# A change to a kernel

A Trainium2 kernel in raw Bass. Each change is traced through the code before it is run; then its result is given, and at the end why.

## The inputs

From the reference program:

~~~python
D_MODEL = 2048
BATCH = 1
SEQ = 256
DEPTH = 1
HEAD_DIM = 128
N_ATTN_HEADS = 8
ATTN_WIDTH = N_ATTN_HEADS * HEAD_DIM
N_CONV_GROUPS = 8
CONV_CH = N_CONV_GROUPS * HEAD_DIM
MIX_WIDTH = ATTN_WIDTH + CONV_CH
IN_COLS = 3 * ATTN_WIDTH + 2 * CONV_CH
CONV_K = 31
MOBA_BLOCK = 256
MOBA_TOPK = 3
Q_CHUNK = 128
D_FF = -(-8 * D_MODEL // (3 * 256)) * 256
N_MOD = 6
RMS_EPS = 1e-6
LN_EPS = 1e-5
NEG_INF = -1e30
CTX_LEN = 256
GRID_W = 64
N_MIXERS = 3
MIXER_NA = 0
MIXER_GMLP = 1
MIXER_CONV = 2
NA_HEADS = 16
HEAD_DIM_2 = D_MODEL // NA_HEADS
WIN_H = 8
WIN_W = 16
QROWS = 2
GM_WIDTH = 2 * D_MODEL
GM_GROUPS = 16
GM_GROUP_DIM = GM_WIDTH // GM_GROUPS
GM_CHUNK = 128
FFN_DIM = 5504
EPS = 1e-6
_drawn_inputs = setup_inputs
def setup_inputs(seed=0):
    out = dict(first_inputs(seed))
    for name, value in second_inputs(seed + 1).items():
        if name != "x":
            out[name + "_2"] = value
    return out
def setup_inputs(seed=0):
    import zlib
    import numpy as np
    out = dict(_drawn_inputs(seed))
    spreads = {}
    factors = {'mix_pre_g': 8.0,
     'mix_post_g': 8.0,
     'conv_b': 5.942,
     'conv_ln_g': 8.0,
     'conv_ln_b': 8.0,
     'ffn_pre_g': 7.252,
     'ffn_post_g': 8.0,
     'norm_mix_g_2': 8.0,
     'b_ada_2': 3.362,
     'na_q_g_2': 8.0,
     'na_k_g_2': 8.0,
     'na_rpb_2': 8.0,
     'ffn_conv_b_2': 42.974,
     'norm_ffn_g_2': 8.0}
    for name, (base, spread) in spreads.items():
        noise = np.random.default_rng([zlib.crc32(name.encode()), seed]).standard_normal(out[name].shape)
        drawn = base * np.exp(spread * noise) if base else spread * noise
        out[name] = __import__('jax').numpy.asarray(drawn.astype(out[name].dtype))
    for name, factor in factors.items():
        out[name] = (out[name] * factor).astype(out[name].dtype)
    return out
~~~

## The kernel

This version passes the check below. Parts that the changes do not touch are left out, as marked.

~~~python
from contextlib import ExitStack
import concourse.bass as bass
from concourse import mybir
F32 = mybir.dt.float32
F32R = mybir.dt.float32r
ALU = mybir.AluOpType
ACT = mybir.ActivationFunctionType
AX = mybir.AxisListType.X
P = 128
D = 2048
KD = D // P
SEQ = 256
NT = SEQ // P
HD = 128
C = 512
GH = C // HD
TILE = 1024
RING = 4
CT = KD * C // TILE
H1 = 8
TAPS = 31
# ... lines 22 to 26 left out
GRID = 64
ROWS = SEQ // GRID
RPB_H, RPB_W = 15, 31
DR = 2 * ROWS - 1
LANES = 2 * GRID
NEG = -1e30
SCALE = float(HD) ** -0.5
RMS_EPS = 1e-6
LN_EPS = 1e-5
T_AG = 0
T_QKV1 = T_AG + 4 * CT
# ... lines 38 to 45 left out
UNITS = 2 * KD
def program(nc, ins, out):
    ctx = ExitStack()
    with ctx:
        names = [0]
        base = -(-nc.sbuf_base // 64) * 64
        def at(name, shape, offset, dt=F32):
            return nc.alloc_sbuf_tensor_at(name, shape, dt, offset=base + offset)
        KB = 1024
        x = at("x", [P, NT, D], 0)
        tmp = at("tmp", [P, D], 16 * KB)
# ... lines 57 to 62 left out
        junk = at("junk", [P, D], 40 * KB)
        raw = at("raw", [P, RING, TILE], 56 * KB)
        w_hi = at("w_hi", [P, RING, TILE], 72 * KB, F32R)
        w_lo = at("w_lo", [P, RING, TILE], 88 * KB, F32R)
        ada = at("ada", [P, 2, TILE], 104 * KB)
        start = [at(f"start{n}", [P, 2, TILE], a * KB) for n, a in enumerate((16, 104, 136, 144))]
        acc0 = at("acc0", [P, D], 112 * KB)
        acc1 = at("acc1", [P, D], 120 * KB)
        ff = at("ff", [P, 48, SEQ], 128 * KB)
        hc_hi = at("hc_hi", [P, KD, SEQ], 144 * KB, F32R)
        hc_lo = at("hc_lo", [P, KD, SEQ], 160 * KB, F32R)
        PADT = TAPS - 1 + SEQ
        u_pad = at("u_pad", [P, H1, PADT], 144 * KB)
        causal = at("causal", [P, NT, SEQ], 154 * KB)
        cvec = at("cvec", [P, 24 + H1 * TAPS], 156 * KB)
        mean1 = at("mean1", [P, P], 158 * KB)
        rstd_ln = at("rstd_ln", [P, SEQ], 159 * KB)
        st_vec = at("st_vec", [112, P], 128 * KB)
# ... lines 81 to 87 stand in the diff
        v_n = at("v_n", [P, 2 * NT, C], E + 12 * KB)
        p_t = at("p_t", [P, 2, C], E + 20 * KB)
        bias_t = at("bias_t", [P, 2, SEQ], E + 24 * KB)
# ... lines 91 to 97 stand in the diff
        gate_t = at("gate_t", [P, GH, SEQ], E + 12 * KB)
        f_hi = at("f_hi", [P, 2, SEQ], E + 16 * KB, F32R)
        f_lo = at("f_lo", [P, 2, SEQ], E + 18 * KB, F32R)
# ... lines 101 to 109 left out
        qg = at("qg", [P, HD], S0 + 3040)
        kg = at("kg", [P, HD], S0 + 3552)
# ... lines 112 to 115 left out
        assert base + S0 + 5024 <= nc.sbuf_usable_end
        ps = ctx.enter_context(nc.psum_tensor("ps", [P, 8, C], F32))
        table_d = nc.dram_tensor("rpb_table", (H2 * DR, GRID, LANES), F32, kind="Internal").ap()
        skew_d = nc.dram_tensor("rpb_skewed", (GRID, H2 * DR, GRID), F32, kind="Internal").ap()
        TABLE_PARTS = 8
        TABLE_ROWS = H2 * DR // TABLE_PARTS
        TABLE_DMAS = H2 + 2 * TABLE_PARTS + 1
        def sem(name):
            return ctx.enter_context(nc.semaphore(name))
        raw_landed = [sem(f"raw_landed{i}") for i in range(RING)]
        hi_ready = sem("hi_ready")
        lo_ready = sem("lo_ready")
# ... lines 128 to 135 left out
        small_landed = sem("small_landed")
# ... lines 137 to 149 left out
        xn_ready = sem("xn_ready")
        hhi_ready = sem("hhi_ready")
        hlo_ready = sem("hlo_ready")
# ... lines 153 to 159 stand in the diff
        dev_ready = sem("dev_ready")
        sq_ready = sem("sq_ready")
        sq_read = sem("sq_read")
# ... lines 163 to 188 left out
        USE2 = {"a1": 0, "q1": 1, "qkv2": 3}
        F_OUT1, F_DOWN1 = 0, KD
        F_OUT2 = F_DOWN1 + FF1 // P
# ... lines 192 to 199 stand in the diff
            return (ff[:, H1 + c, :], u_pad[:, c, tap:tap + SEQ],
                    cvec[:, 3 * H1 + c * TAPS + tap:3 * H1 + c * TAPS + tap + 1])
        def prob_of(u, nkt):
            return prob_1[:, u % 4, :] if nkt == NT else prob[:, u % 2, :]
        HALVES = 2
        HK = KD // HALVES
        BLOCKS = KD // 2
        HOPS = 2 * KD
        HTILES = 3 * HK // 2
        START_TILES = HALVES * HTILES
        EARLY_UNITS = 2 * UNITS - 7 * CT
        block = ctx.enter_context(nc.Block())
        @block.sync
        def _(sp):
            def tile_cols(T, j, w, j2, col, width=C):
                s = j % RING
                dst = raw[:, s, 0:2 * width].rearrange("p (k n) -> p k n", k=2)
                src = w.rearrange("(k p) n -> p k n", p=P)[:, 2 * j2:2 * j2 + 2, bass.ds(col, width)]
                sp.wait_ge(lo_ready, T + j + 1)
                sp.dma_start(dst, src).then_inc(raw_landed[s], 16)
            def tile_rows(T, j, w, row):
                s = j % RING
                src = w[bass.ds(row, P), j % 2 * TILE:(j % 2 + 1) * TILE]
                sp.wait_ge(lo_ready, T + j + 1)
                sp.dma_start(raw[:, s, :], src).then_inc(raw_landed[s], 16)
            def unit(w, sec, n, row, half):
                src = w[bass.ds(row, P), sec * D + half * TILE:sec * D + (half + 1) * TILE]
                sp.wait_ge(ada_used, n + 1)
                sp.dma_start(ada[:, half, :], src).then_inc(ada_landed[half], 16)
            def bias_row(n, which, b, sec):
                acc = (acc0, acc1, tmp)[which]
                sp.wait_ge(acc_clear, n)
                sp.dma_start(acc[0:1, :], b[0:1, sec * D:(sec + 1) * D]).then_inc(acc_bias[which], 16)
            w_in, w_out1, w_gate, w_up1, w_down1 = (ins[k][0] for k in ("w_in", "w_out", "w_gate", "w_up", "w_down"))
            w_qkv, w_o2, w_up2, w_down2 = (ins[k][0] for k in ("na_w_qkv_2", "na_w_o_2", "ffn_w_up_2", "ffn_w_down_2"))
            ada1, ada2 = ins["ada_w"][0], ins["w_ada_2"][0]
            b1, b2 = ins["ada_b"], ins["b_ada_2"]
            bias_row(1, 1, b1, 0)
            bias_row(2, 0, b1, 1)
            def ag_col(i, g):
                return (3 + g) * H1 * HD + C * i
            sp.wait_ge(vec_landed, 16 * 7)
            def start_tile(n):
                tile_cols(T_AG, n, w_in, n // 3, ag_col(*((0, 0), (0, 1), (1, 0))[n % 3]))
            for s in range(HALVES):
                for p_ in range(BLOCKS * s, BLOCKS * (s + 1)):
                    q = p_ % BLOCKS
                    if q == BLOCKS - 1:
                        for n in range(RING):
                            start_tile(HTILES * s + n)
                    for sec in range(2):
# ... lines 251 to 253 left out
                        src = ada1[2 * q * P:2 * (q + 1) * P, sec * D + s * TILE:sec * D + (s + 1) * TILE]
                        sp.dma_start(start[slot][:, :, :], src.rearrange("(k p) n -> p k n", p=P))\
                            .then_inc(start_landed[slot], 16)
                    if s and 1 <= q <= RING:
                        start_tile(HTILES * s - RING + q - 1)
                for n in range(RING, 2 * RING):
                    start_tile(HTILES * s + n)
            def qkv1(i, j):
                tile_cols(T_QKV1 + 3 * CT * i, j, w_in, j % CT, j // CT * H1 * HD + C * i)
            def mixer_unit(n):
                unit(ada1, 2 + n // UNITS, UNITS * 2 + n, n % UNITS // 2 * P, n % 2)
            bias_row(3, 0, b1, 2)
            bias_row(4, 1, b1, 3)
            sp.wait_ge(start_step, HALVES * HOPS)
            for n in range(EARLY_UNITS):
                mixer_unit(n)
                if n % 2:
                    start_tile(START_TILES - RING + n // 2)
            for j in range(3):
                tile_cols(T_AG, START_TILES + j, w_in, j, ag_col(1, 1))
            for n in range(CT):
                if n + 3 < CT:
                    tile_cols(T_AG, START_TILES + n + 3, w_in, n + 3, ag_col(1, 1))
                else:
                    qkv1(0, n + 3 - CT)
                mixer_unit(EARLY_UNITS + n)
            for i in range(2):
                for n in range(3 * CT):
# ... lines 282 to 288 left out
                    mixer_unit(EARLY_UNITS + CT + 3 * CT * i + n)
            def rows_pairs(T0, w, pairs, per_pair=0, sec=0, n0=0, ada_w=None, start=0):
                with sp.Fori(start, pairs) as i:
# ... lines 292 to 321 left out
            def ff1_loop(start, end, w, sec, n0):
                with sp.Fori(start, end) as i:
# ... lines 324 to 345 left out
            def qkv2(i, j):
                tile_cols(T_QKV2 + i * (3 * CT), j, w_qkv, j % CT, i * C + j // CT * D)
# ... lines 348 to 363 left out
            with sp.Fori(1, 3) as i:
# ... lines 365 to 402 left out
        def _(pool):
# ... lines 404 to 412 left out
            pool.affine_select(out=ident[:, :], in_=ident[:, :], compare_op=ALU.not_equal, fill=1.0, base=0,
                               pattern=[[-1, P]], channel_multiplier=1).then_inc(const_ready, 1)
            pool.memset(mean1[:, :], 1.0 / (H1 * HD)).then_inc(const_ready, 1)
# ... lines 416 to 438 stand in the diff
            lo_dr, lane = RPB_H // 2 - (ROWS - 1), GRID - 1 - RPB_W // 2
            for h in range(H2):
                pool.dma_start(tab[h * DR:(h + 1) * DR, lane:lane + RPB_W],
# ... lines 442 to 448 left out
            for n in range(TABLE_PARTS):
                src = bass.AP(table_d.tensor, n * TABLE_ROWS * GRID * LANES + GRID - 1,
                              [[LANES - 1, GRID], [GRID * LANES, TABLE_ROWS], [1, GRID]])
                pool.dma_start(skew_s[:, n * TABLE_ROWS:(n + 1) * TABLE_ROWS, :], src).then_inc(table_landed, 16)
# ... lines 453 to 463 left out
            def unit_bias(i, u):
                c = u % 2
                pool.wait_ge(max_ready, i * PER_GROUP + (UNITS1 + u - 1))
                for r in range(2):
                    src = skew_d[:, bass.ds(i * (GH * DR) + (u // 2 * DR + ROWS - 1 - 2 * c - r), ROWS), :]
                    pool.dma_start(bias_t[r * GRID:(r + 1) * GRID, c, :],
                                   src.rearrange("p a b -> p (a b)")).then_inc(bias_landed[c], 16)
            with pool.Fori(0, 4) as i:
# ... lines 472 to 474 left out
        def _(act):
# ... lines 476 to 480 left out
            def hi(T, j):
                s = j % RING
                act.wait_ge(raw_landed[s], T * (16 // RING) + 16 * (j // RING + 1))
                act.wait_ge(tile_used, T + j + 1)
                act.activation(w_hi[:, s, :], raw[:, s, :], ACT.Copy).then_inc(hi_ready, 1)
            def chunk_wait(T, j):
                act.wait_ge(tile_used, T + (j + RING))
            act.wait_ge(const_ready, 1)
            rows = ("c", "c_2", "c_ctx_2", "mix_pre_g", "ffn_pre_g", "norm_mix_g_2", "norm_ffn_g_2")
            for n, name in enumerate(rows):
                v = ins[name]
# ... lines 492 to 505 stand in the diff
            act.wait_ge(tr_done[1], 1)
            act.activation(cvec[:, :], ps[:, 7, 0:24 + H1 * TAPS], ACT.Copy).then_inc(tr_free[1], 1)
            act.wait_ge(tr_done[0], 2)
            act.activation(fcw[:, 0:3, :], ps[:, 6, 0:258].rearrange("p (t r) -> p t r", t=3), ACT.Copy).then_inc(tr_free[0], 1)
            act.wait_ge(tr_done[1], 2)
            act.activation(fcw[:, 3, :], ps[:, 7, 0:86], ACT.Copy).then_inc(tr_free[1], 1)
            link(act.activation(stat[:, 63:64], ones[:, 0:1], ACT.Copy))
            def row_squares(n, src, hold=None):
                if hold is not None:
                    act.wait_ge(*hold)
                act.activation(junk[:, :], src, ACT.Square, accum_out=stat[:, 32 + n % 4:33 + n % 4]).then_inc(ss_ready, 1)
                act.wait_ge(ss_ready, n + 1)
                act.activation(stat[:, 36 + n % 4:37 + n % 4], stat[:, 32 + n % 4:33 + n % 4], ACT.Sqrt,
                               scale=1.0 / D, bias=eps_rms[:, :]).then_inc(std_ready, 1)
            def modulated(n0, m_, e, idx):
                for o in range(NT):
# ... lines 522 to 526 left out
                    for k in range(4):
                        kk = 4 * e + k
                        s = act.activation(h_f[:, o, k * P:(k + 1) * P], ps[:, 6 + t, k * P:(k + 1) * P], ACT.Identity,
                                           scale=cols[:, idx, kk:kk + 1], bias=cols[:, idx + 1, kk:kk + 1])
# ... lines 531 to 541 left out
            for s in range(HALVES):
                for n in range(RING):
                    hi(T_AG, HTILES * s + n)
                for e in (2 * s, 2 * s + 1):
                    modulated(0, M["start"] + 1 + s, e, 0)
                for n in range(RING, HTILES):
                    hi(T_AG, HTILES * s + n)
            for j in range(3):
                hi(T_AG, START_TILES + j)
            def sigmoid_of_g(tiles):
                chunk_wait(T_AG, tiles)
# ... lines 553 to 575 stand in the diff
            for n in range(CT):
                if n == 4:
                    act.dma_start(post1[:, :], ins["mix_post_g"][0:1, :].to_broadcast([P, D])).then_inc(post_landed, 16)
# ... lines 579 to 585 stand in the diff
                    act.wait_ge(max_ready, U + (u + 1))
                    act.activation(prob_of(u, nkt), prob_of(u, nkt), ACT.Exp,
                                   bias=stat[:, u % 2:u % 2 + 1], accum_out=stat[:, 4 + u % 2:5 + u % 2]).then_inc(exp_ready, 1)
                def out_of(u):
                    act.wait_ge(o_done, U + (u + 1))
                    act.activation(ff[:, head(u // 2), u % 2 * P:(u % 2 + 1) * P],
                                   ps[:, 2 + u % 2, 0:P].unsqueeze(1), ACT.Copy).then_inc(o_used, 1)
                exp(0)
                for u in range(PER_GROUP):
# ... lines 595 to 597 left out
                    act.wait_ge(tr_done[u % 2], Mb + (u // 2 + 1))
                    act.activation(p_t[:, u % 2, 0:nkt * P], ps[:, 6 + u % 2, 0:nkt * P], ACT.Copy).then_inc(tr_free[u % 2], 1)
                    if u >= 1:
# ... lines 601 to 609 stand in the diff
                def evacuate(dst, b):
                    for t in range(NT):
                        s = act.activation(dst[:, t, :], ps[:, 2 * b + t, :], ACT.Copy)
                    s.then_inc(pair_free[b], 1)
                def evacuate_columns(dst, pair):
                    for b in range(2):
                        s = act.activation(dst[:, 2 * b:2 * b + 2, 0:SEQ],
                                           ps[:, 2 * pair + b, :].rearrange("p (g n) -> p g n", g=2), ACT.Copy)
                    s.then_inc(pair_free[pair], 1)
# ... lines 619 to 647 stand in the diff
                for g in range(H1):
                    act.activation(ff[:, 8 + g, :], ff[:, 8 + g, :], ACT.Silu,
                                   scale=cvec[:, H1 + g:H1 + g + 1], bias=cvec[:, 2 * H1 + g:2 * H1 + g + 1])\
                        .then_inc(silu_done, 1)
                act.wait_ge(silu_done, H1)
            def stage_hi(F, k, src):
                act.activation(f_hi[:, k % 2, :], src, ACT.Copy).then_inc(fhi_ready, 1)
            def rows_phase(T0, F0, K, after_first=lambda: None):
                def one_k(k):
                    return ff[:, bass.ds(k, 1), :].rearrange("p o n -> p (o n)")
                act.wait_ge(tile_used, T0 + RING)
                stage_hi(F0, 0, one_k(0))
                after_first()
                with act.Fori(0, K // 2 - 1) as i:
# ... lines 662 to 678 left out
            def y_squares(n, Tend):
                act.wait_ge(tile_used, Tend + RING)
# ... lines 681 to 697 left out
            act.dma_start(post2[:, :], ins["ffn_post_g"][0:1, :].to_broadcast([P, D])).then_inc(post_landed, 16)
            with act.Fori(0, NCH - 1) as i:
# ... lines 700 to 709 left out
            for t in range(NT):
                act.dma_start(ctx_n[t][:, :], ins["ctx_2"][0, t * P:(t + 1) * P, :]).then_inc(ctx_landed, 16)
# ... lines 712 to 717 left out
            def qkv2(i, following):
# ... lines 719 to 721 left out
                def squares(b, n):
# ... lines 723 to 725 left out
                    act.activation(stat[:, 16:24], stat[:, 8:16], ACT.Sqrt, scale=1.0 / HD,
                                   bias=eps_rms[:, :]).then_inc(head_std, 1)
                def transposed(dst, m_, at_):
                    for b in range(2):
                        act.wait_ge(tr_done[b], m_ + 1)
                        act.activation(dst[:, 2 * b:2 * b + 2, at_:at_ + SEQ],
                                       ps[:, 6 + b, :].rearrange("p (g n) -> p g n", g=2), ACT.Copy).then_inc(tr_free[b], 1)
# ... lines 733 to 747 left out
                for half, b in ((0, 2), (1, 0)):
                    for t in range(NT):
                        s = act.activation(v_n[:, NT * half + t, :], ps[:, 2 * b + t, :], ACT.Copy)
# ... lines 751 to 753 left out
            with act.Fori(0, 3) as i:
# ... lines 755 to 760 left out
            def middle_tap(pair, col, groups):
                for b in range(2):
                    for g in range(2 * b, min(2 * b + 2, groups)):
                        act.activation(conv_t[:, g, :], ps[:, 2 * pair + b, g % 2 * SEQ:(g % 2 + 1) * SEQ], ACT.Identity,
                                       scale=fcw[:, 1, bass.ds(col + g, 1)],
# ... lines 766 to 780 left out
            with act.Fori(0, NCH - 1) as i:
# ... lines 782 to 794 left out
        def _(dve):
# ... lines 796 to 800 left out
            def lo(T, j):
                s = j % RING
                dve.wait_ge(hi_ready, T + (j + 1))
                dve.tensor_tensor(w_lo[:, s, :], raw[:, s, :], w_hi[:, s, :].bitcast(F32), ALU.subtract).then_inc(lo_ready, 1)
            def unit(n, k, half, vec, acc, then_ctx=None):
# ... lines 806 to 808 left out
                ins_ = dve.scalar_tensor_tensor(out=a, in0=ada[:, half, :], scalar=cact[:, bass.ds(k + vec * KD, 1)],
                                                in1=a, op0=ALU.mult, op1=ALU.add)
                if then_ctx is not None:
                    a2 = then_ctx[:, half * TILE:(half + 1) * TILE]
                    ins_ = dve.scalar_tensor_tensor(out=a2, in0=ada[:, half, :], scalar=cact[:, bass.ds(k + 2 * KD, 1)],
                                                    in1=a2, op0=ALU.mult, op1=ALU.add)
# ... lines 815 to 821 left out
            def scale_cols(M_, idx, g):
                for b in range(2):
                    dve.wait_ge(tr_done[b], M_ + 1)
                    dve.scalar_tensor_tensor(out=cols[:, idx, 8 * b:8 * b + 8], in0=ps[:, 6 + b, 0:8], scalar=1.0,
                                             in1=vecs[:, g + 8 * b:g + 8 * b + 8], op0=ALU.add, op1=ALU.mult)\
                        .then_inc(tr_free[b], 1)
            def gate_rows(M_, post=None):
                for c in range(4):
                    b = c % 2
                    dve.wait_ge(tr_done[b], M_ + c // 2 + 1)
                    dst = acc0[:, c * C:(c + 1) * C]
                    if post is not None:
                        ins_ = dve.tensor_tensor(dst, ps[:, 6 + b, :], post[:, c * C:(c + 1) * C], ALU.mult)
                    else:
                        ins_ = dve.tensor_copy(dst, ps[:, 6 + b, :])
# ... lines 837 to 845 left out
            def split(n0, m_, e, hi_, lo_):
                for o in range(NT):
# ... lines 848 to 854 left out
                    dve.tensor_tensor(lo_[at_], f, hi_[at_].bitcast(F32), ALU.subtract).then_inc(hlo_ready, 1)
            def first_chunk(T, n0, m_, units, extra=lambda n: None):
                split(n0, m_, 0, h_hi, h_lo)
                for n in range(CT):
# ... lines 859 to 861 left out
                    lo(T, n + 3)
# ... lines 863 to 868 left out
            for s in range(HALVES):
                for o in range(HOPS * s, HOPS * (s + 1)):
# ... lines 871 to 873 left out
                        dve.wait_ge(start_landed[slot], 16 * (p_ // 2 + 1))
                    if o >= 2:
                        dve.wait_ge(start_step, o - 1)
# ... lines 877 to 886 stand in the diff
                dve.tensor_copy(cols[:, 1, ks], ps[:, 6, 0:HK]).then_inc(tr_free[0], 1)
                dve.wait_ge(tr_done[1], m_ + 1)
                dve.scalar_tensor_tensor(out=cols[:, 0, ks], in0=ps[:, 7, 0:HK], scalar=1.0,
                                         in1=vecs[:, 48 + HK * s:48 + HK * (s + 1)], op0=ALU.add, op1=ALU.mult)\
# ... lines 891 to 895 left out
            def conv_in(i, a, pair):
                dve.wait_ge(pair_free[1], i + 2)
                for t in range(NT):
                    s = dve.tensor_tensor(u_pad[:, i * GH + 2 * t:i * GH + 2 * t + 2, TAPS - 1:PADT],
                                          ps[:, a + t, :].rearrange("p (g n) -> p g n", g=2),
                                          nat_a[:, t, :].rearrange("p (g n) -> p g n", g=2), ALU.mult)
                s.then_inc(pair_free[pair], 1)
            def mixer_unit(n):
                unit(UNITS * 2 + n, n % UNITS // 2, n % 2, 0, (acc0, acc1)[n // UNITS])
# ... lines 905 to 912 stand in the diff
            conv_in(0, 0, 0)
            for n in range(CT):
                lo(T_AG, START_TILES + n + 3)
                mixer_unit(EARLY_UNITS + n)
            conv_in(1, 4, 2)
            def softmax(U, Mb, nkt, bias, landed, beside):
                def max_of(u):
# ... lines 920 to 929 left out
                    link(dve.scalar_tensor_tensor(out=pr[:, 0:SEQ], in0=ps[:, b, 0:SEQ], scalar=SCALE,
                                                  in1=bias[:, b, :], op0=ALU.mult, op1=ALU.add), off[0])
# ... lines 932 to 934 left out
                for u in range(PER_GROUP):
# ... lines 936 to 939 left out
                    link(dve.reciprocal(stat[:, 6 + b:7 + b], stat[:, 4 + b:5 + b]), off[0])
                    pr = prob_of(u, nkt)
                    dve.tensor_scalar(pr, pr, stat[:, 6 + b:7 + b], None, ALU.mult).then_inc(p_ready, 1)
# ... lines 943 to 949 stand in the diff
                    return
                taps_done[0] += 1
                tap, c = o // len(DVE_CONV), DVE_CONV[o % len(DVE_CONV)]
                dst, src, wv = conv_operands(c, tap)
                if tap == 0:
                    s = dve.tensor_scalar(dst, src, wv, cvec[:, c:c + 1], ALU.mult, ALU.add)
                else:
# ... lines 957 to 965 stand in the diff
                T = T_QKV1 + i * (3 * CT)
                for n in range(CT, 3 * CT):
                    if i == 1 and n == 2 * CT + 6:
                        dve.wait_ge(tr_done[0], M["ln"] + 1)
                        dve.tensor_tensor(cv, cv, ps[:, 6, 0:SEQ].unsqueeze(1).to_broadcast([P, H1, SEQ]), ALU.subtract)\
# ... lines 971 to 989 stand in the diff
            softmax(PER_GROUP, M["att1"], NT, causal, None, lambda u: None)
            def stage_lo(F, k, src):
                dve.wait_ge(fhi_ready, F + 1)
                dve.tensor_tensor(f_lo[:, k % 2, :], src, f_hi[:, k % 2, :].bitcast(F32), ALU.subtract).then_inc(flo_ready, 1)
            def rows_pair(T, F, k0, units, last=False):
                def one_k(k):
                    return ff[:, bass.ds(k, 1), :].rearrange("p o n -> p (o n)")
                lo(T, 3)
                units(0)
                stage_lo(F + 1, 1, one_k(k0 + 1))
                lo(T, 4)
                units(1)
                lo(T, 5)
# ... lines 1003 to 1005 left out
                lo(T, 6)
                units(3)
            def rows_first(F0):
                stage_lo(F0, 0, ff[:, 0, :])
# ... lines 1010 to 1014 left out
            with dve.Fori(0, KD // 2 - 1) as i:
# ... lines 1016 to 1020 left out
            def update(done, norm, n=0):
                for o in range(NT):
# ... lines 1023 to 1036 left out
                    for half in range(2):
                        xt = x[:, t, half * TILE:(half + 1) * TILE]
                        s = dve.tensor_tensor(xt, xt, scr[half][:, :], ALU.add)
# ... lines 1040 to 1045 left out
            def gate_up_1(start, end, units):
                with dve.Fori(start, end) as i:
                    T = T_FF1 + CT + i * (2 * CT)
                    for n in range(CT):
                        lo(T, n + 3)
                        units(i, n)
                    up_act(i)
                    for n in range(CT, 2 * CT):
                        lo(T, n + 3)
                        units(i, n)
            def up_act(i):
                dve.wait_ge(tile_used, T_FF1 + 2 * CT + RING + i * (2 * CT))
                dve.wait_ge(pair_free[0], i + (USE0["gate1"] + 2))
                for b in range(2):
                    s = dve.tensor_tensor(ff[:, bass.ds(i * GH + 2 * b, 2), :],
# ... lines 1061 to 1088 left out
            for n in range(CT):
                lo(T, n + 3)
# ... lines 1091 to 1094 left out
            with dve.Fori(0, 16) as i:
                rows_pair(T_DOWN1 + i * 4, F_DOWN1 + i * 2, i * 2,
                          lambda j: unit(i * 2 + (UNITS * 7 + j), i, j, 1, acc1, tmp) if j < 2 else None)
            with dve.Fori(16, FF1 // P // 2 - 1) as i:
# ... lines 1099 to 1118 left out
            def qkv2(i, following):
# ... lines 1120 to 1141 left out
                def steps_of(n0):
                    for n in range(n0, n0 + CT):
                        lo(T, n + 3)
                        u = n - CT
                        unit(i * 16 + (UNITS * 8 + u), i * 4 + u // 4, u % 2, 1, (acc0, acc1)[u // 2 % 2])
                head_norm(nat_a, 2, 0, qg)
                steps_of(CT)
                head_norm(nat_b, 0, 1, kg)
                dve.wait_ge(tr_done[1], i * 7 + (M["qkv2"] + 1))
                head_norm(nat_a, 1, 2, kg)
                steps_of(2 * CT)
                softmax(i * PER_GROUP + UNITS1, Mb + 3, 2 * NT, bias_t, i * (32 * GH),
                        lambda u: lo(T, 3 * CT + u + 3) if following else None)
                assert steps[0] - before == S
            with dve.Fori(0, 3) as i:
# ... lines 1157 to 1166 left out
            with dve.Fori(0, KD // 2 - 1) as i:
# ... lines 1168 to 1172 left out
            dve.wait_ge(tile_used, T_FF2 + RING)
# ... lines 1174 to 1181 left out
            def outer_taps(pair, done, col, groups, CV, bs=(0, 1)):
                for b in bs:
                    gs = range(2 * b, min(2 * b + 2, groups))
                    dve.wait_ge(cv_ready, CV + gs[-1] + 1)
                    for g in gs:
                        z = ps[:, 2 * pair + b, g % 2 * SEQ:(g % 2 + 1) * SEQ]
                        y = conv_t[:, g, 1:SEQ]
                        s = dve.scalar_tensor_tensor(out=y, in0=z[:, 0:SEQ - 1], scalar=fcw[:, 0, bass.ds(col + g, 1)],
                                                     in1=y, op0=ALU.mult, op1=ALU.add)
                    link(s, off[0])
                    for g in gs:
                        z = ps[:, 2 * pair + b, g % 2 * SEQ:(g % 2 + 1) * SEQ]
                        y = conv_t[:, g, 0:SEQ - 1]
                        s = dve.scalar_tensor_tensor(out=y, in0=z[:, 1:SEQ], scalar=fcw[:, 2, bass.ds(col + g, 1)],
                                                     in1=y, op0=ALU.mult, op1=ALU.add)
# ... lines 1197 to 1200 left out
                dve.tensor_copy(stat[:, 62:63], stat[:, 63:64]).then_inc(pair_free[pair], 1)
            def times_gate(i, groups):
                for b in range(2):
                    n = min(2, groups - 2 * b)
                    dve.wait_ge(sig_ready, i * 2 + (b + 1))
                    dve.tensor_tensor(ff[:, bass.ds(i * GH + 2 * b, n), :], conv_t[:, 2 * b:2 * b + n, :],
                                      gate_t[:, 2 * b:2 * b + n, :], ALU.mult).then_inc(ff_ready, 1)
            def gate_up_2(start, end, units):
                S = 4
                with dve.Fori(start, end) as i:
# ... lines 1211 to 1213 left out
                    for n in range(CT, 2 * CT):
                        lo(T, n + 3)
# ... lines 1216 to 1218 left out
                    for n in range(2 * CT, 3 * CT):
                        lo(T, n + 3)
# ... lines 1221 to 1225 left out
                    assert steps[0] - before == S
# ... lines 1227 to 1237 left out
            for n in range(CT, 2 * CT):
                lo(T, n + 3)
# ... lines 1240 to 1246 left out
            with dve.Fori(0, K // 2 - 1) as i:
                rows_pair(T_DOWN2 + i * 4, F_DOWN2 + i * 2, i * 2, none)
            i = K // 2 - 1
            lo(T_DOWN2 + 4 * i, 3)
            stage_lo(F_DOWN2 + 2 * i + 1, 1, ff[:, 2 * i + 1, :])
            lo(T_DOWN2 + 4 * i, 4)
            lo(T_DOWN2 + 4 * i, 5)
            stage_lo(F_DOWN2 + 2 * i + 2, 0, ff[:, 2 * i + 2, :])
            dve.wait_ge(tile_used, T_END + RING)
            update(3 * NT, False)
        @block.tensor
        def _(pe):
# ... lines 1259 to 1265 stand in the diff
                if not (isinstance(m_, int) and m_ == 0):
                    pe.wait_ge(tr_free[b], m_)
            def chunk_tile(T, j0, j, targets, width=C):
                s = (j0 + j) % RING
                pe.wait_ge(lo_ready, T + (j0 + j + 1 + RING))
                for (hi_, lo_, pair, use) in targets:
                    if j == 0:
                        pe.wait_ge(pair_free[pair], use + 1)
                    for kk in range(2):
                        k = 2 * j + kk
                        wh = w_hi[:, s, kk * width:(kk + 1) * width]
                        wl = w_lo[:, s, kk * width:(kk + 1) * width]
                        for t in range(NT):
                            o = ps[:, 2 * pair + t, 0:width]
# ... lines 1280 to 1289 left out
            def columns_tile(T, j0, j, pair, use, width=C):
                s = (j0 + j) % RING
                pe.wait_ge(lo_ready, T + (j0 + j + 1 + RING))
                if j == 0:
                    pe.wait_ge(pair_free[pair], use + 1)
                for kk in range(2):
                    k = 2 * j + kk
                    for g in range(width // P):
                        o = ps[:, 2 * pair + g // 2, g % 2 * SEQ:(g % 2 + 1) * SEQ]
                        a = slice(kk * width + g * P, kk * width + (g + 1) * P)
                        pe.matmul(o, w_hi[:, s, a], h_hi[:, k, :], start=(k == 0 and g % 2 == 0), stop=False)
                        pe.matmul(o, w_hi[:, s, a], h_lo[:, k, :], start=False, stop=False)
                        mm = pe.matmul(o, w_lo[:, s, a], h_hi[:, k, :], start=False,
                                       stop=(k == KD - 1 and (g % 2 == 1 or g == width // P - 1)))
                mm.then_inc(tile_used, 1)
            def columns_chunk(T, j0, pair, use, width=C):
                for j in range(CT):
                    columns_tile(T, j0, j, pair, use, width)
            def to_columns(src, m_, groups=GH):
                for b in range(2):
                    bank_free(b, m_)
                    for g in range(2 * b, min(2 * b + 2, groups)):
                        for t in range(NT):
                            mm = pe.transpose(ps[:, 6 + b, (g % 2 * NT + t) * P:(g % 2 * NT + t + 1) * P],
                                              src[:, t, g * P:(g + 1) * P], ident[:, :])
# ... lines 1315 to 1329 left out
            def scaled_rows(src, slot, m_, e, xn):
                for o in range(NT):
# ... lines 1332 to 1334 left out
                    for k in range(4):
                        kk = 4 * e + k
                        mm = pe.matmul(ps[:, 6 + t, k * P:(k + 1) * P], src(t)[:, kk * P:(kk + 1) * P],
# ... lines 1338 to 1355 left out
            pe.wait_ge(small_landed, 16 * 8)
            pe.transpose(ps[:, 7, 0:24], st_c24[:, :], ident[0:24, 0:24])
            for g in range(H1):
                mm = pe.transpose(ps[:, 7, 24 + g * TAPS:24 + (g + 1) * TAPS], st_cw[:, g * P:(g + 1) * P],
                                  ident[0:TAPS, 0:TAPS])
            mm.then_inc(tr_done[1], 1)
            bank_free(0, 1)
            for t in range(3):
                mm = pe.transpose(ps[:, 6, t * 86:(t + 1) * 86], st_fc[:, t, :], ident[0:86, 0:86])
            mm.then_inc(tr_done[0], 1)
            bank_free(1, 1)
            pe.transpose(ps[:, 7, 0:86], st_fc[:, 3, :], ident[0:86, 0:86]).then_inc(tr_done[1], 1)
            for s in range(HALVES):
                m_ = M["start"] + 3 * s
                pe.wait_ge(start_step, HOPS * (s + 1))
# ... lines 1371 to 1378 left out
                for n in range(HTILES):
# ... lines 1380 to 1382 left out
                    columns_tile(T_AG, HTILES * s + n - j, j, n % 3, 0)
            columns_chunk(T_AG, START_TILES, 1, 1)
            def attention(U, Mb, nkt, first, beside):
# ... lines 1386 to 1389 left out
                def values(u):
# ... lines 1391 to 1393 left out
                    for k in range(nkt):
                        mm = pe.matmul(ps[:, 2 + u % 2, 0:P], v_n[:, k, u // 2 * HD:(u // 2 + 1) * HD],
# ... lines 1396 to 1417 left out
            columns_chunk(T_QKV1, 0, 2, USE2["q1"])
            for i in range(2):
                T = T_QKV1 + i * (3 * CT)
# ... lines 1421 to 1427 stand in the diff
                        mm.then_inc(tr_done[0], 1)
                def qkv_written():
                    pe.wait_ge(pair_free[2], i + (USE2["q1"] + 2))
# ... lines 1431 to 1440 left out
            for g in range(H1):
                mm = pe.matmul(ps[:, 7, 0:SEQ], mean1[:, :], tmp[:, g * SEQ:(g + 1) * SEQ], start=(g == 0), stop=(g == H1 - 1))
# ... lines 1443 to 1446 left out
            def row_tile(T, k, F, first, last):
                pe.wait_ge(flo_ready, F + 1)
                for half in range(2):
                    s = (2 * k + half) % RING
                    pe.wait_ge(lo_ready, T + (half + 1 + RING))
                    for t in range(NT):
                        a = slice(t * P, (t + 1) * P)
                        for c in range(2):
                            o = ps[:, 4 * t + 2 * half + c, :]
                            wh, wl = w_hi[:, s, c * C:(c + 1) * C], w_lo[:, s, c * C:(c + 1) * C]
# ... lines 1457 to 1460 left out
            def rows_phase(T0, F0, K, m_, uses):
                for b in range(2):
                    pe.wait_ge(tr_free[b], m_)
                for p_, u in enumerate(uses):
# ... lines 1465 to 1467 left out
                with pe.Fori(1, (K - 1) // 2) as i:
# ... lines 1469 to 1477 left out
            def gate_up_1(start_, end):
                with pe.Fori(start_, end) as i:
# ... lines 1480 to 1521 left out
            with pe.Fori(0, 3) as i:
# ... lines 1523 to 1531 left out
            for start_, end in ((0, 4), (4, NCH - 2)):
                with pe.Fori(start_, end) as i:
# ... lines 1534 to 1546 left out
_INS = ["x", "c", "ada_w", "ada_b", "mix_pre_g", "mix_post_g", "w_in", "conv_w", "conv_b", "conv_ln_g", "conv_ln_b",
        "w_out", "ffn_pre_g", "ffn_post_g", "w_gate", "w_up", "w_down", "c_2", "ctx_2", "c_ctx_2", "norm_mix_g_2",
        "norm_ffn_g_2", "w_ada_2", "b_ada_2", "na_w_qkv_2", "na_q_g_2", "na_k_g_2", "na_rpb_2", "na_w_o_2",
        "ffn_w_up_2", "ffn_conv_w_2", "ffn_conv_b_2", "ffn_w_down_2"]
def kernel(**inputs):
# ... lines 1552 to 1555 left out
    arrays, ins = {}, {}
    for name in _INS:
        a = np.ascontiguousarray(inputs[name])
        arrays[f"in_{name}"] = a
        ins[name] = nc.dram_tensor(f"in_{name}", a.shape, mybir.dt.from_np(a.dtype), kind="ExternalInput").ap()
# ... lines 1561 to 1564 left out
~~~

## The check

Each version is built for the chip and then run in the instruction-level simulator with its race detector on. The run must end, and the outputs must be finite and agree with the reference within bounds. A version can fail by a data race, a semaphore race, a deadlock, NaN or inf, wrong values, a read of memory that it has not written, or a refusal by the build. The simulator fills memory that was never written with NaN and refuses most reads of bytes that still belong to an earlier tile.

## Change 1, to the kernel above

~~~diff
--- before.py
+++ after.py
@@ -81,7 +81,7 @@
         st_c24 = at("st_c24", [24, P], 128 * KB + 512)
         st_cw = at("st_cw", [TAPS, H1 * P], 129 * KB)
         st_fc = at("st_fc", [86, 4, P], 133 * KB)
-        taps = at("taps", [P, 6, SEQ], 170 * KB)
+        taps = at("taps", [P, 2, 4, SEQ], 168 * KB)
         E = 176 * KB
         q_t = at("q_t", [P, GH, SEQ], E)
         k_t = at("k_t", [P, GH, 2 * SEQ], E + 4 * KB)
@@ -91,7 +91,7 @@
         diag = at("diag", [P, 4, P], E + 24 * KB)
         ctx_n = [at("ctx_n0", [P, D], E + 8 * KB), at("ctx_n1", [P, D], E - 4 * KB)]
         scr = [at("scr0", [P, TILE], E + 4 * KB), at("scr1", [P, TILE], E + 20 * KB)]
-        post1 = at("post1", [P, D], 162 * KB)
+        post1 = at("post1", [P, D], 160 * KB)
         post2 = at("post2", [P, D], E + 8 * KB)
         sig = at("sig", [P, NT, C], E)
         conv_t = at("conv_t", [P, GH, SEQ], E + 8 * KB)
@@ -153,7 +153,7 @@
         sig_ready = sem("sig_ready")
         conv_step = sem("conv_step")
         conv_prod = sem("conv_prod")
-        conv_pool = sem("conv_pool")
+        conv_add = sem("conv_add")
         std_ready = sem("std_ready")
         head_ss = sem("head_ss")
         head_std = sem("head_std")
@@ -192,8 +192,10 @@
         F_DOWN2 = F_OUT2 + KD
         UNITS1 = 16
         PER_GROUP = 2 * GH
-        CONV_PRODUCTS = [(tap, pair) for tap in range(TAPS) for pair in range(2)] + [(tap, 2) for tap in range(TAPS)]
-        CONV_SUMS = 3 * (TAPS - 1)
+        CONV_ROUNDS = [(tap, 0, 4) for tap in range(TAPS)] + [(tap, 4, 6) for tap in range(TAPS)]
+        CONV_ADDS = 2 * (TAPS - 1)
+        def conv_rounds(step):
+            return 1 + step % 2
         DVE_CONV = (6, 7)
         DVE_CONV_OPS = len(DVE_CONV) * TAPS
         def conv_operands(c, tap):
@@ -416,23 +418,16 @@
             link(pool.memset(causal[:, :, :], 0.0))
             pool.affine_select(out=causal[:, :, :], in_=causal[:, :, :], compare_op=ALU.is_ge, fill=NEG, base=0,
                                pattern=[[P, NT], [-1, SEQ]], channel_multiplier=1).then_inc(const_ready, 1)
-            for j in range(START_TILES):
-                pool.wait_ge(hi_ready, T_AG + j + 1)
-                pool.tensor_tensor(w_lo[:, j % RING, :], raw[:, j % RING, :], w_hi[:, j % RING, :].bitcast(F32),
-                                   ALU.subtract).then_inc(lo_ready, 1)
+            for n, name in enumerate(("conv_b", "conv_ln_g", "conv_ln_b")):
+                pool.dma_start(st_c24[H1 * n:H1 * (n + 1), :], ins[name].rearrange("a (r n) -> (a r) n", n=P))\
+                    .then_inc(small_landed, 16)
+            pool.dma_start(st_cw[:, :], ins["conv_w"][0]).then_inc(small_landed, 16)
+            pool.dma_start(st_fc[:, 0:3, :], ins["ffn_conv_w_2"][0].rearrange("t (r n) -> r t n", n=P)).then_inc(small_landed, 16)
+            pool.dma_start(st_fc[:, 3, :], ins["ffn_conv_b_2"][0].rearrange("(r n) -> r n", n=P)).then_inc(small_landed, 16)
+            pool.dma_start(qg[:, :], ins["na_q_g_2"][0:1, :].to_broadcast([P, HD])).then_inc(small_landed, 16)
+            pool.dma_start(kg[:, :], ins["na_k_g_2"][0:1, :].to_broadcast([P, HD])).then_inc(small_landed, 16)
             pool.wait_ge(start_step, HALVES * HOPS)
             pool.memset(u_pad[:, :, 0:TAPS - 1], 0.0).then_inc(const_ready, 1)
-            def add_product(a, r, pair, ahead, behind):
-                dst = ff[:, H1 + 2 * pair:H1 + 2 * pair + 2, :]
-                pool.wait_ge(conv_prod, a + (ahead + 1))
-                pool.wait_ge(conv_pool, a + (3 - behind))
-                pool.tensor_tensor(dst, dst, taps[:, 2 * (r % 3):2 * (r % 3) + 2, :], ALU.add).then_inc(conv_pool, 1)
-            with pool.Fori(0, 2 * (TAPS - 1) // 6) as i:
-                for r in range(6):
-                    add_product(i * 6 + r, r, r % 2, 2, 2)
-            with pool.Fori(2 * (TAPS - 1) // 3, CONV_SUMS // 3) as i:
-                for r in range(3):
-                    add_product(i * 3 + r, r, 2, 3, 1)
             pool.wait_ge(x_ready, NT)
             link(pool.memset(tab[:, :], 0.0))
             rpb = ins["na_rpb_2"][0]
@@ -492,14 +487,6 @@
                 v = v.rearrange("(r n) -> r n", n=P) if len(v.shape) == 1 else v.rearrange("a (r n) -> (a r) n", n=P)
                 act.dma_start(st_vec[KD * n:KD * (n + 1), :], v).then_inc(vec_landed, 16)
             act.dma_start(x[:, :, :], ins["x"][0].rearrange("(t p) d -> p t d", p=P)).then_inc(x_landed, 16)
-            for n, name in enumerate(("conv_b", "conv_ln_g", "conv_ln_b")):
-                act.dma_start(st_c24[H1 * n:H1 * (n + 1), :], ins[name].rearrange("a (r n) -> (a r) n", n=P))\
-                    .then_inc(small_landed, 16)
-            act.dma_start(st_cw[:, :], ins["conv_w"][0]).then_inc(small_landed, 16)
-            act.dma_start(st_fc[:, 0:3, :], ins["ffn_conv_w_2"][0].rearrange("t (r n) -> r t n", n=P)).then_inc(small_landed, 16)
-            act.dma_start(st_fc[:, 3, :], ins["ffn_conv_b_2"][0].rearrange("(r n) -> r n", n=P)).then_inc(small_landed, 16)
-            act.dma_start(qg[:, :], ins["na_q_g_2"][0:1, :].to_broadcast([P, HD])).then_inc(small_landed, 16)
-            act.dma_start(kg[:, :], ins["na_k_g_2"][0:1, :].to_broadcast([P, HD])).then_inc(small_landed, 16)
             act.wait_ge(tr_done[0], 1)
             act.activation(cact[:, :], ps[:, 6, 0:48], ACT.Silu).then_inc(cact_ready, 1)
             act.activation(vecs[:, :], ps[:, 6, 0:112], ACT.Copy).then_inc(tr_free[0], 1)
@@ -553,23 +540,23 @@
                 for t in range(NT):
                     s = act.activation(nat_a[:, t, :], ps[:, 2 + t, :], ACT.Sigmoid)
                 s.then_inc(pair_free[1], 1)
-            products = [0, 0]
+            rounds = [0, 0]
             def conv_products(times):
                 for _ in range(times):
-                    if products[0] == len(CONV_PRODUCTS):
+                    if rounds[0] == len(CONV_ROUNDS):
                         return
-                    tap, pair = CONV_PRODUCTS[products[0]]
-                    a = products[1]
-                    products[0] += 1
-                    products[1] += tap > 0
-                    if tap and a >= 3:
-                        act.wait_ge(conv_pool, a)
-                    for c in (2 * pair, 2 * pair + 1):
+                    tap, c0, c1 = CONV_ROUNDS[rounds[0]]
+                    a = rounds[1]
+                    rounds[0] += 1
+                    rounds[1] += tap > 0
+                    if tap and a >= 2:
+                        act.wait_ge(conv_add, a - 1)
+                    for c in range(c0, c1):
                         dst, src, wv = conv_operands(c, tap)
                         if tap == 0:
                             s = act.activation(dst, src, ACT.Identity, scale=wv, bias=cvec[:, c:c + 1])
                         else:
-                            s = act.activation(taps[:, a % 3 * 2 + c % 2, :], src, ACT.Copy, scale=wv)
+                            s = act.activation(taps[:, a % 2, c - c0, :], src, ACT.Copy, scale=wv)
                     s.then_inc(conv_prod, 1)
             sigmoid_of_g(START_TILES)
             act.wait_ge(const_ready, 5)
@@ -579,7 +566,7 @@
                     act.wait_ge(pair_free[0], 2)
                 hi(T_AG, START_TILES + n + 3)
                 if n > 4:
-                    conv_products(2)
+                    conv_products(1)
             sigmoid_of_g(START_TILES + CT)
             def attention(U, Mb, nkt, head, beside):
                 def exp(u):
@@ -601,9 +588,8 @@
                         out_of(u - 1)
                 out_of(PER_GROUP - 1)
             for n in range(CT):
-                conv_products(1)
                 hi(T_QKV1, n + 3)
-                conv_products(1)
+                conv_products(conv_rounds(n))
             act.wait_ge(pair_free[2], 2)
             for i in range(2):
                 T = T_QKV1 + i * (3 * CT)
@@ -619,29 +605,27 @@
                 chunk_wait(T, CT)
                 evacuate_columns(q_t, 2)
                 for n in range(CT, 2 * CT):
-                    conv_products(1)
                     hi(T, n + 3)
-                    conv_products(1)
+                    conv_products(conv_rounds(n))
                 chunk_wait(T, 2 * CT)
                 evacuate_columns(k_t, 0)
                 for n in range(2 * CT, 3 * CT):
                     if i == 1 and n == 3 * CT - 1:
                         act.wait_ge(dev_ready, 1)
                         act.activation(tmp[:, :], ff[:, 8:16, :].rearrange("p g n -> p (g n)"), ACT.Square).then_inc(sq_ready, 1)
-                    conv_products(1)
                     hi(T, n + 3)
-                    conv_products(1)
+                    conv_products(conv_rounds(n))
                 chunk_wait(T, 3 * CT)
                 evacuate(v_n, 1)
                 def beside_first(u):
                     hi(T, 3 * CT + u + 3)
-                    conv_products(2)
+                    conv_products(conv_rounds(u))
                 if i == 0:
                     attention(0, M["att1a"], NT, lambda h: slice(h, h + 1), beside_first)
                     continue
                 act.wait_ge(tr_done[1], M["ln"] + 1)
                 act.activation(rstd_ln[:, :], ps[:, 7, 0:SEQ], ACT.Sqrt, bias=eps_ln[:, :]).then_inc(tr_free[1], 1)
-                assert products[0] == len(CONV_PRODUCTS)
+                assert rounds[0] == len(CONV_ROUNDS)
                 attention(PER_GROUP, M["att1"], NT, lambda h: slice(GH + h, GH + h + 1), lambda u: None)
             def scaled_silu():
                 act.wait_ge(ln_ready, 1)
@@ -877,10 +861,14 @@
                     a = (acc1, acc0)[sec][:, s * TILE:(s + 1) * TILE]
                     dve.scalar_tensor_tensor(out=a, in0=start[slot][:, kt, :], scalar=cact[:, k:k + 1],
                                              in1=a, op0=ALU.mult, op1=ALU.add).then_inc(start_step, 1)
+                    if s and o % 2 and 4 < o - HOPS < 5 + 2 * (HTILES - RING):
+                        lo(T_AG, RING + (o - HOPS - 5) // 2)
                 if s == 0:
                     dve.wait_ge(const_ready, 2)
                     make_diag(0, 1)
                     make_diag(1, 0)
+                for n in range(RING):
+                    lo(T_AG, HTILES * s + n)
                 m_ = M["start"] + 3 * s
                 ks = slice(HK * s, HK * (s + 1))
                 dve.wait_ge(tr_done[0], m_ + 1)
@@ -905,8 +893,8 @@
             dve.wait_ge(acc_bias[0], 32)
             dve.wait_ge(acc_bias[1], 32)
             for n in range(EARLY_UNITS):
+                lo(T_AG, START_TILES - HTILES + RING + n)
                 mixer_unit(n)
-            dve.wait_ge(lo_ready, START_TILES + RING)
             for j in range(3):
                 lo(T_AG, START_TILES + j)
             dve.wait_ge(start_step, HALVES * HOPS)
@@ -943,7 +931,22 @@
                     beside(u)
             off = [0]
             dve.wait_ge(const_ready, 5)
-            taps_done = [0]
+            taps_done = [0, 0, 0]
+            def conv_sums(times):
+                for _ in range(times):
+                    if taps_done[1] == len(CONV_ROUNDS):
+                        return
+                    tap, c0, c1 = CONV_ROUNDS[taps_done[1]]
+                    taps_done[1] += 1
+                    if tap == 0:
+                        continue
+                    a = taps_done[2]
+                    taps_done[2] += 1
+                    dve.wait_ge(conv_prod, taps_done[1])
+                    if a:
+                        dve.wait_ge(conv_add, a)
+                    dst = ff[:, H1 + c0:H1 + c1, :]
+                    dve.tensor_tensor(dst, dst, taps[:, a % 2, 0:c1 - c0, :], ALU.add).then_inc(conv_add, 1)
             def conv_taps():
                 o = taps_done[0]
                 if o == DVE_CONV_OPS:
@@ -957,9 +960,13 @@
                     dve.wait_ge(conv_step, o - len(DVE_CONV) + 1)
                     s = dve.scalar_tensor_tensor(out=dst, in0=src, scalar=wv, in1=dst, op0=ALU.mult, op1=ALU.add)
                 s.then_inc(conv_step, 1)
+            conv_sums(CT - 5)
             for n in range(CT):
                 lo(T_QKV1, n + 3)
                 mixer_unit(EARLY_UNITS + CT + n)
+                conv_sums(conv_rounds(n))
+                if n > 1:
+                    conv_taps()
             dve.wait_ge(pair_free[2], 2)
             cv = ff[:, H1:2 * H1, :]
             for i in range(2):
@@ -971,19 +978,21 @@
                             .then_inc(dev_ready, 1)
                         dve.wait_ge(dev_ready, 1)
                         dve.tensor_copy(stat[:, 62:63], ps[:, 6, 0:1]).then_inc(tr_free[0], 1)
-                    conv_taps()
                     lo(T, n + 3)
                     conv_taps()
                     mixer_unit(EARLY_UNITS + CT + 3 * CT * i + n)
+                    conv_sums(conv_rounds(n))
+                    conv_taps()
                 def beside(u):
                     lo(T, 3 * CT + u + 3)
+                    mixer_unit(EARLY_UNITS + 4 * CT + u)
+                    conv_sums(conv_rounds(u))
                     conv_taps()
-                    mixer_unit(EARLY_UNITS + 4 * CT + u)
                 if i == 0:
                     softmax(0, M["att1a"], NT, causal, None, beside)
                     dve.wait_ge(post_landed, 16)
                     gate_rows(M["a_g1"], post1)
-            assert taps_done[0] == DVE_CONV_OPS
+            assert taps_done == [DVE_CONV_OPS, len(CONV_ROUNDS), CONV_ADDS]
             dve.wait_ge(tr_free[1], M["ln"] + 1)
             link(dve.reciprocal(rstd_ln[:, :], rstd_ln[:, :]))
             dve.tensor_tensor(cv, cv, rstd_ln[:, :].unsqueeze(1).to_broadcast([P, H1, SEQ]), ALU.mult).then_inc(ln_ready, 1)
@@ -1259,7 +1268,6 @@
             pe.sem_inc(lo_ready, RING)
             pe.sem_inc(tile_used, RING)
             pe.sem_inc(ada_used, 2 + 2 * UNITS)
-            pe.sem_inc(conv_pool, 2)
             for s in pair_free:
                 pe.sem_inc(s, 1)
             def bank_free(b, m_):
@@ -1421,7 +1429,7 @@
                 def conv_mean():
                     if i == 1:
                         pe.wait_ge(conv_step, DVE_CONV_OPS)
-                        pe.wait_ge(conv_pool, 2 + CONV_SUMS)
+                        pe.wait_ge(conv_add, CONV_ADDS)
                         bank_free(0, M["ln"])
                         for g in range(H1):
                             mm = pe.matmul(ps[:, 6, 0:SEQ], mean1[:, :], ff[:, H1 + g, :], start=(g == 0), stop=(g == H1 - 1))
~~~

### Trace

1. The diff in order.
   - `taps` becomes [P,2,4,SEQ] at 168 KB, and `post1` moves to 160 KB.
   - Semaphore `conv_pool` becomes `conv_add`.
   - `CONV_PRODUCTS` becomes `CONV_ROUNDS`: 31 rounds on channels 0-3, then 31 on 4-5, with `CONV_ADDS` = 60.
   - Pool loses its start-tile subtractions and conv sums, and gains the eight `small_landed` DMAs taken from ACT.
   - ACT issues whole rounds, alternating two `taps` slots.
   - DVE gains `lo` for tiles 0-23, gains `conv_sums`, and calls `conv_taps` earlier.
   - PE drops `pe.sem_inc(conv_pool, 2)` and waits `conv_add` >= 60.

2. Space. `taps` takes 2·4·256·4 = 8192 bytes, 168 to 176 KB, ending where `E` starts. `post1` takes 8 KB, 160 to 168. `rstd_ln` is 159 to 160, and `u_pad` ends near 152.9. The start slot at 144 KB ends at 152. No printed tensor live in the conv phase shares the new bytes: `hc_lo` and `ctx_n1` (172 to 180) belong to later phases, which follow `conv_mean`. Some placements are left out; nothing is assumed about them.

3. Small DMAs on Pool. The count is 3 + 1 + 2 + 2 = 8, matching `pe.wait_ge(small_landed, 16 * 8)`. Only the full total is waited for there, as the Trainium skill's DMA page requires for completion. All are plain loads, which the GpSimd queue can issue. The destinations (128.5 to 135 KB and S0) miss the start slots at 136 and 144. No Pool wait precedes them in the printed lines except its own constants, so PE is not needed for them.

4. Does DVE subtract every start tile once, in order? HTILES = 12, HOPS = 32, START_TILES = 24, EARLY_UNITS = 8. After the first half: tiles 0-3. In the second half, o-32 = 5, 7, ..., 19 gives tiles 4-11. After it: 12-15. The early units use 24-12+4+n = 16-23. Then 24-26. The sequence is complete, so `lo_ready` keeps its meaning, and the removed `wait_ge(lo_ready, START_TILES + RING)` only separated two writers that are now one engine.

5. Can the hop loop now deadlock against SP? SP issues tile 8 at q=1, after that block's two start loads; it needs `lo_ready` >= 9, which with PE's 4 credits is tile 4 subtracted. DVE does that after hop 5 of the half, which lies in block q=1, already loaded. Tile 9 at q=2 needs tile 5, hop 7; tile 10 at q=3 needs hop 9; tile 11 at q=4 needs hop 11, in q=2. In reverse, subtraction 8 at hop 13 (q=3) needs raw tile 8 from q=1; subtraction 11 at hop 19 (q=4) needs tile 11, issued after q=4's loads. Tiles 12-15 at q=7 need subtractions 8-11, complete by hop 19. No circle. Subtraction 4 also needs `hi(4)`, hence PE tile 0, which needs start_step 32 and the first-half h; DVE's part of that is in left-out lines ahead of the second half's loop.

6. The tail. Tiles 16-19 need subtractions 12-15, which DVE makes before reading `tr_done` for the half. `hi(12)` needs PE tile 8, in the first half's twelve. Tile 20 follows mixer unit 1 and needs subtraction 16, DVE's first early step. Tile 23 follows unit 7, whose ada slot needs DVE unit 5; DVE subtracts 23 only in step n=7, after unit 6. This drains.

7. Is `w_lo` safely overwritten? `hi` waits `tile_used` for the slot's prior tile before incrementing `hi_ready`, and `lo` waits `hi_ready`, so the chain from PE covers it.

8. Conv handshake. Sum a reads slot a%2. ACT before writing it for a >= 2 waits `conv_add >= a - 1`, meaning sums 0..a-2 finished: right for two slots. DVE waits `conv_prod` >= round index + 1 and, for its own read after write on `ff`, `conv_add >= a`. For a=0, `conv_prod` 2 covers tap 0 and tap 1. At round 31 (tap 0, channels 4-5) nothing is added; sum 30 waits `conv_prod` 33. Last: a=59 waits 62 rounds. Shapes: [P,4,SEQ] or [P,2,SEQ] on both sides, all in SBUF at partition 0.

9. Same calls on both sides? ACT: 3 in the AG loop, 12, then 24, then 12 beside attention, giving 51; the remaining 11 fall in i=1's first eight steps. DVE: `conv_sums(3)`, 12, 24, 12, then the rest: equal. ACT's second round of a step needs the last sum of DVE's previous step; DVE's sum needs ACT's round of the same step, already alongside `hi`/`lo` of that step. No loop. Beside attention the sums wait on the same ACT call that `lo` already waits on.

10. Does ACT read `u_pad` channels 4-5 early? Round 31 comes after `act.wait_ge(pair_free[2], 2)`, since only 15 rounds precede it. Channels 0-3 rest on the `pair_free[0]` wait, whose condition is left out.

11. Does DVE read `u_pad` channels 6-7 before its own `conv_in(1, 4, 2)` is complete? `conv_taps` now precedes `dve.wait_ge(pair_free[2], 2)`, and the skill's VectorE page says program order does not make same-engine read-after-write safe. The first call is at n=2. At n=1, `lo(T_QKV1, 4)` waits for `hi(4)`, which waits `tile_used` for QKV1 tile 0. That PE tile begins with `pe.wait_ge(pair_free[2], 2)`, as USE2["q1"] is 1, and `conv_in` raises exactly that count. Its completion reaches DVE through PE and ACT, so `if n > 1` is just enough.

12. Tap totals: 6 + 32 + 8 = 46, with 16 more in i=1 by n=15; 62 is met well before DVE's `ln` wait at n=22. Each tap waits `conv_step >= o - 1`, its channel's preceding write. The final assertion gives [62, 62, 60]. PE waits exactly 60, with no credit left over from the removed increment. All work finishes no later than in the old schedule (ACT's products ended around n=19), so `conv_mean` does not wait for later tiles than before.

13. Removed Pool waits: the `u_pad` memset still waits start_step 64, protecting the start slot at 144; the table code still waits `x_ready`, beyond the conv phase.

14. Weighing: no fault is found. The riskiest new access is the early `conv_taps` read of `u_pad`, closed by `pe.wait_ge(pair_free[pair], use + 1)` through `tile_used` and `hi_ready`. Residual risk lies in left-out placements and attention ordering. The forecast is a pass.

Verdict before the run: it passes the check (chance of passing: 86 in 100).

### Result

The version passed the check. It also gave the right result on a Trainium2 chip.

## Why change 1 passed

A near version deadlocked:

~~~text
DeadlockException: Deadlock detected!
simulate(): machine quiescent with 42 timeline(s) still parked — deadlock:
  core 0 I-173: parked on SemWait { wait: SyncWait { sync_type: semaphore, id: 105, ant_name: Some("lo_ready"), wait_mode: sem_ge_imm, wait_value: Some(9), wait_reg: None }, receive_overhead_ns: 0 }
  core 0 I-2486: parked on SemWait { wait: SyncWait { sync_type: semaphore, id: 113, ant_name: Some("start_step"), wait_mode: sem_ge_imm, wait_value: Some(64), wait_reg: None }, receive_overhead_ns: 35 }
[cut]
~~~

From that version to this one:

~~~diff
--- before.py
+++ after.py
@@ -862,12 +862,10 @@
                     dve.scalar_tensor_tensor(out=a, in0=start[slot][:, kt, :], scalar=cact[:, k:k + 1],
                                              in1=a, op0=ALU.mult, op1=ALU.add).then_inc(start_step, 1)
-                    if s and o % 2 and o - HOPS > 8 and o - HOPS < 8 + 2 * (HTILES - RING):
-                        lo(T_AG, RING + (o - HOPS - 9) // 2)
+                    if s and o % 2 and 4 < o - HOPS < 5 + 2 * (HTILES - RING):
+                        lo(T_AG, RING + (o - HOPS - 5) // 2)
                 if s == 0:
                     dve.wait_ge(const_ready, 2)
                     make_diag(0, 1)
                     make_diag(1, 0)
-                if s:
-                    lo(T_AG, HTILES - 1)
                 for n in range(RING):
                     lo(T_AG, HTILES * s + n)
~~~

The rule comes from the code: SP issues in program order, and a tile load stops on `sp.wait_ge(lo_ready, T + j + 1)` until DVE has freed its slot. With PE's four credits, tile 8 waits for 9, so for subtractions of tiles 0 to 4. SP meets it in the second half at q=1, after that block's start loads and ahead of all later ones. Each block feeds four hops, so q=1 covers hops 4 to 7.

This version subtracts tile 4 after hop 5, by `4 < o - HOPS < 5 + 2 * (HTILES - RING)`, using only loaded blocks. Tiles 5, 6 and 7 follow hops 7, 9 and 11, while tiles 9, 10 and 11 are requested at q=2, 3 and 4, after those blocks' loads. No wait closes a circle.

In the near version `o - HOPS > 8` put the first subtraction after hop 9. Hop 8 needs block q=2, which SP had not issued. I-173, likely SP at tile 8, is parked on `lo_ready` 9; I-2486 awaits `start_step` 64, which DVE could not reach.

Before the change Pool did these subtractions independently of the hops. The near version would also have subtracted tile 11 twice, at hop 23 and by `lo(T_AG, HTILES - 1)`; no run reached that.

The trace in hindsight. The forecast was right. Step 5 decided it: it paired tile 8 with the subtraction after hop 5 in block q=1, exactly the relation whose loss deadlocked the near version. Three details of the trace are off, none of which changes the verdict. Step 2 passes over `ff`, whose 48 blocks run from 128 to 176 KB and so share the new bytes; the conv phase uses only its blocks 0 to 15, which end at 144 KB. Step 10 says that the condition of the `pair_free[0]` wait is left out, but by the line numbers the wait stands under the printed `if n == 4:`, ahead of ACT's first round at n=5. Step 11 calls `if n > 1` just enough, but at n=1 `conv_taps` would already follow `lo(T_QKV1, 4)`, so the test is one step stricter than needed. Recounted: tile 23 follows unit 7, needing six used units; rounds are 3+12+24+12 = 51 plus 11; taps are 6+32+8 = 46 plus 16. Steps 2 and 5 left parts resting on omitted placements and DVE lines. The simulator pass settles these for its run, and the chip run gave the right result.

To carry over. When work gating a ring's loads moves to an engine that also consumes data issued by the same DMA queue, check for each blocking load that the work freeing its slot needs only data issued earlier on that queue.
